# A change to a kernel

A Trainium2 kernel in raw Bass. Each change is traced through the code before it is run; then its result is given, and at the end why.

## The inputs

From the reference program:

~~~python
D_MODEL = 1024
BATCH = 1
SEQ = 512
DEPTH = 2
BLOCK = 128
EPS = 1e-6
HEAD_DIM = 64
SB_HEADS = 8
SW_HEADS = 8
SW_KV_HEADS = 2
SW_GROUP = SW_HEADS // SW_KV_HEADS
WINDOW = 128
SB_WIDTH = SB_HEADS * HEAD_DIM
SW_Q_WIDTH = SW_HEADS * HEAD_DIM
SW_KV_WIDTH = SW_KV_HEADS * HEAD_DIM
EVEN_SPLITS = [SB_WIDTH, SB_WIDTH, SB_WIDTH, SW_Q_WIDTH, SW_KV_WIDTH, SW_KV_WIDTH]
EVEN_IN_WIDTH = sum(EVEN_SPLITS)
EVEN_OUT_WIDTH = SB_WIDTH + SW_Q_WIDTH
REL_BUCKETS = 32
REL_MAX_DIST = 128
MLA_HEADS = 16
MLA_NOPE_DIM = 64
MLA_ROPE_DIM = 32
MLA_V_DIM = 64
MLA_Q_RANK = 384
MLA_KV_RANK = 256
MLA_DOWN_WIDTH = MLA_Q_RANK + MLA_KV_RANK + MLA_ROPE_DIM
ROPE_THETA = 10000.0
FFN_HIDDEN = -(-8 * D_MODEL // (3 * 256)) * 256
N_EVEN = (DEPTH + 1) // 2
N_ODD = DEPTH // 2
F32 = jnp.float32
DEPTH_2 = 1
MIX_DIM = D_MODEL
RWKV_HEADS = 8
RWKV_HEAD_DIM = 64
RWKV_DIM = RWKV_HEADS * RWKV_HEAD_DIM
LORA_W = 64
LORA_A = 64
LORA_G = 128
DIFF_HEADS = 4
DIFF_HEAD_DIM = 64
Q_BLOCK = 128
def setup_inputs(seed=0):
    out = dict(first_inputs(seed))
    for name, value in second_inputs(seed + 1).items():
        if name != "x":
            out[name + "_2"] = value
    return out
def setup_inputs(seed=0):
    import zlib
    import numpy as np
    out = dict(_drawn_inputs(seed))
    spreads = {}
    factors = {'even_sinks': 2.958,
     'mla_q_norm': 8.0,
     'mla_kv_norm': 7.014,
     'k_k_2': 8.0,
     'ln_x_b_2': 5.959,
     'lambda_q1_2': 4.301,
     'lambda_k1_2': 4.157,
     'lambda_q2_2': 5.789,
     'conv_b_2': 3.486}
    for name, (base, spread) in spreads.items():
        noise = np.random.default_rng([zlib.crc32(name.encode()), seed]).standard_normal(out[name].shape)
        drawn = base * np.exp(spread * noise) if base else spread * noise
        out[name] = __import__('jax').numpy.asarray(drawn.astype(out[name].dtype))
    for name, factor in factors.items():
        out[name] = (out[name] * factor).astype(out[name].dtype)
    return out
~~~

## The kernel

This version passes the check below. Parts that the changes do not touch are left out, as marked.

~~~python
from contextlib import ExitStack
import math
import numpy as np
import concourse.bass as bass
from concourse import mybir
F32 = mybir.dt.float32
F32R = mybir.dt.float32r
BF16 = mybir.dt.bfloat16
I32 = mybir.dt.int32
ACT = mybir.ActivationFunctionType
ALU = mybir.AluOpType
AX = mybir.AxisListType
P = 128
SEQ = 512
D = 1024
# ... lines 16 to 24 left out
CH = 64
NCH = SEQ // CH
LAM_INIT = 0.8 - 0.6
BL = 32
UW = 2048
CONST_COLS = {}
def constants():
# ... lines 32 to 34 left out
    def put(name, a):
        full = np.zeros((P, a.shape[1]), np.float32)
        full[: a.shape[0]] = a
        at = sum(c.shape[1] for c in cols)
# ... lines 39 to 82 left out
VECTORS = [("attn_norm", 16), ("ffn_norm", 16), ("final_norm", 8), ("ln_attn_pre_2", 8), ("ln_attn_post_2", 8),
# ... lines 84 to 87 left out
def units_of(stages, d):
    units = []
    def rows(w, k0, kt, n0, n):
        return w[k0 * P:(k0 + kt) * P, n0:n0 + n].rearrange("(t p) n -> p t n", p=P)
# ... lines 92 to 126 left out
    first = {}
    for n, (name, _) in enumerate(units):
# ... lines 129 to 137 left out
def build(nc, d, out, scratch, stages):
    units, first = units_of(stages, d)
# ... lines 140 to 155 left out
    with ExitStack() as ctx:
# ... lines 157 to 160 left out
        banks = ctx.enter_context(nc.psum_tensor("banks", [P, 8 * 512], F32))
        bank = [banks[:, 512 * i:512 * (i + 1)] for i in range(8)]
        nconst = d["const_cols"].shape[1]
        con = sb("con", [P, nconst])
# ... lines 165 to 171 left out
        with nc.sbuf_tensor("under_split", [P, 2 * KT * SEQ], F32) as under_split:
            pass
        XH = sb("XH", [P, KT, SEQ], F32R)
        XL = sb("XL", [P, KT, SEQ], F32R)
        w_raw = sb("w_raw", [P, 2, UW])
        w_hi = sb("w_hi", [P, 2, UW], F32R)
        w_lo = sb("w_lo", [P, 2, UW], F32R)
        ARENA = 101 * 256
        with nc.sbuf_tensor("under_arena", [P, ARENA], F32R) as under_arena:
            pass
        arena = sb("arena", [P, ARENA])
        def C(name):
            at, n = CONST_COLS[name]
            return con[:, at:at + n]
        ident = C("ident")
        taken = [0]
        def region(n, *shape):
            a = arena[:, taken[0]:taken[0] + n]
            taken[0] += n
            assert taken[0] <= ARENA, taken[0] * 4
            if len(shape) == 2:
                return a.rearrange("p (a b) -> p a b", b=shape[1])
            if len(shape) == 3:
                return a.rearrange("p (a b c) -> p a b c", b=shape[1], c=shape[2])
            if len(shape) == 4:
                return a.rearrange("p (a b c e) -> p a b c e", b=shape[1], c=shape[2], e=shape[3])
            return a
# ... lines 199 to 204 left out
        w_loaded = [sem("w_loaded0"), sem("w_loaded1")]
        w_hi_ready = sem("w_hi_ready")
# ... lines 207 to 277 left out
        ot_turned = sem("ot_turned")
        ot_hi = sem("ot_hi")
        ot_lo = sem("ot_lo")
# ... lines 281 to 348 left out
        gn_gate = sem("gn_gate")
# ... lines 350 to 352 left out
        taken[0] = 0
        NS = region(1024, 2, 512)
        NTMP = region(1024, 2, 512)
# ... lines 356 to 359 left out
        taken[0] = base0
        xtok = region(4096, ST, D)
        vrow = region(3 * P, 3, P)
        taken[0] = base0
# ... lines 364 to 386 left out
        QL_AT = [sb_at + 1280 + 512 * t for t in range(3)] + [1280]
        SBL_AT = [sb_at + 3072 + 1280 * i for i in range(3)] + [otok_at]
        def sb_tile(n, lower=False):
            at = (qa_at, ka_at)[n // 4] + 512 * (n % 4)
            if lower:
                at = QL_AT[n] if n < 4 else base0 + 512 * (n - 4)
# ... lines 393 to 399 left out
        taken[0] = base0
# ... lines 401 to 411 left out
        early_hi, early_lo = (under_arena[:, at:at + 1024].rearrange("p (a b) -> p a b", b=512) for at in early_at)
        taken[0] = base1
# ... lines 414 to 416 left out
        latent_at = taken[0]
        region(ST * D)
        PTm = arena[:, latent_at:latent_at + 4 * 512].rearrange("p (a b) -> p a b", b=512)
        pair_hi, pair_lo = (under_arena[:, latent_at + 2048 + 512 * i:latent_at + 2560 + 512 * i] for i in range(2))
# ... lines 421 to 425 left out
        assert taken[0] == early_at[1]
        taken[0] = base1
# ... lines 428 to 432 left out
        lora1 = region(SEQ)
        decay = region(4 * 4 * NCH, 4, 4, NCH)
        base2 = taken[0]
        qd = region(8 * SEQ, 8, SEQ)
        kd = region(8 * SEQ, 8, SEQ)
        vd = [NTMP[:, 0, :]] + [region(512) for _ in range(3)]
        taken[0] -= 3 * 512
# ... lines 440 to 446 left out
        wup = NTMP
        resets = NS[:, 0, :]
        taken[0] = base0
# ... lines 450 to 452 left out
        raw_a, raw_b = (w_raw[:, (first["mix_out"] + i) % 2, :] for i in range(2))
# ... lines 454 to 457 left out
        Xc = XTs
        otok_d = under_split[:, 6144:8192].rearrange("p (b a d) -> p a b d", b=4, a=4)
        outer = NS.rearrange("p a b -> p (a b)")
        taken[0] = base2
        KV = region(512, 2, 4, CH)
        KKtok = region(512, 2, 4, CH)
# ... lines 464 to 473 stand in the diff
        Aq = region(NCH * 4 * BL, NCH * 4, BL)
        VAtok = region(1024, 2, 2, 4, CH)
        taken[0] = base0
        Xi = region(1024, 2, 512)
        XiT = region(1024, 2, 512)
        sinks = small[:, 0:8]
# ... lines 480 to 484 left out
        wneg, wsum, wrinv = (small[:, at:at + 8].rearrange("p (a k) -> p a k", k=2) for at in (90, 106, 188))
# ... lines 486 to 506 left out
        def rwkv_tile(j):
            if j >= 12:
                return (lora0, lora1)[j - 12]
            return (rr, kk, vv)[j // 4][:, j % 4, :]
        c0 = vcol["conv_w_2"]
        def V3(i, c, tap, half):
            at = c0 + 44 * tap + 22 * half + c
            return vec[:, bass.ds(i * 2 + at, 1)]
        def VB(i, c, half):
            at = vcol["conv_b_2"] + 22 * half + c
            return vec[:, bass.ds(i * 2 + at, 1)]
        OT_TILES = {"even": 4, "mla": 8, "mix2": 4}
        OT_AT = {"even": 4, "mla": 0, "mix2": 4}
# ... lines 520 to 522 left out
        for half in range(2):
            ATT[f"mla{half}"] = dict(g0=24 * half, list=[(2 * p + e, i, tiles) for p in range(4)
                                                         for i, tiles in enumerate(causal_groups()) for e in range(2)])
# ... lines 526 to 530 left out
        ot_base = {}
# ... lines 532 to 615 left out
        read_of = units_read()
# ... lines 617 to 654 left out
        def compact(b, at=0):
            return pairs(bank[b][:, at:at + 4 * CH])
        def two_banks(b, at=0):
# ... lines 658 to 674 left out
        VAR, GATE = (4, 5), (6, 7)
# ... lines 676 to 679 left out
        EVEN_OUT = ((0, 7), (2, 2), (1, 7), (3, 2))
# ... lines 681 to 684 left out
        SBOFF = {0: 0, 1: 512, 3: 896, 2: 1024}
# ... lines 686 to 692 left out
        def _(sp):
            sp.dma_start(con[:, 0:2 * P], d["const_cols"][:, 0:2 * P]).then_inc(setup_loaded, 16)
            sp.dma_start(vrow[:, :, :], d["vec_rows"].rearrange("(a p) n -> p a n", p=P)).then_inc(setup_loaded, 16)
            def load(slot, src):
                kt, n = src.shape[1], src.shape[2]
                dst = w_raw[:, slot, 0:kt * n].rearrange("p (t n) -> p t n", n=n)
                sp.dma_start(dst, src).then_inc(w_loaded[slot], 16)
# ... lines 700 to 736 left out
            def half_unit(half):
                rows = slice(KT // 2 * half, KT // 2 * (half + 1))
# ... lines 739 to 743 left out
            sp.dma_start(*half_unit(1)).then_inc(w_loaded[0], 16)
# ... lines 745 to 747 left out
            sp.dma_start(con[:, 2 * P:nconst], d["const_cols"][:, 2 * P:nconst]).then_inc(consts_loaded, 16)
            u = 2
            while u < NU:
                stage = units[u][0]
                if stage.endswith("_up"):
                    gate, up, _ = ffn_weights(stage[:4])
# ... lines 754 to 771 left out
                else:
# ... lines 773 to 775 left out
                    if u == first["mix_out"] + 1:
                        sp.wait_ge(rw_t, NCH)
                    load_plain(u)
                    u += 1
            for t in range(ST):
                rows = slice(P * t, P * (t + 1))
                for n in range(2):
# ... lines 783 to 787 left out
                    sp.dma_start(out[0][rows, cols], fin[:, t, cols]).then_inc(stored, 16)
            sp.wait_ge(stored, 16 * 2 * ST)
        @block.gpsimd
        def _(pool):
# ... lines 792 to 822 left out
            for s in stages:
# ... lines 824 to 830 left out
                if s == "ffn2":
                    sum_squares("post")
                    at = vcol["ln_ffn_post_2"]
# ... lines 834 to 845 left out
                if s == "mix2":
# ... lines 847 to 853 left out
                    pool.dma_start(wup[0:64, 0, :], d["w_decay_up_2"][0]).then_inc(wup_loaded, 16)
                    pool.dma_start(wup[64:128, 0, :], d["w_iclr_up_2"][0]).then_inc(wup_loaded, 16)
                    pool.dma_start(wup[:, 1, :], d["w_gate_up_2"][0]).then_inc(wup_loaded, 16)
# ... lines 857 to 863 left out
                    pool.wait_ge(w_lo_ready, first["mix_out"])
# ... lines 865 to 867 left out
                    pool.wait_ge(*read_of[first["mix_out"] - 1])
# ... lines 869 to 911 left out
        def _(act):
# ... lines 913 to 919 left out
            def split(u):
                if u >= NU:
                    return
                act.wait_ge(w_loaded[u % 2], 16 * (u // 2 + 1))
                if u >= 2:
                    act.wait_ge(*read_of[u - 2])
                for to, frm in split_pieces(u, w_raw, w_hi):
                    last = act.activation(to, frm, ACT.Copy)
                last.then_inc(w_hi_ready, 1)
# ... lines 929 to 953 left out
            def turned_kept(k):
                act.wait_ge(turned, 10 + k + 1)
                act.activation(X[:, k, :], bank[TURN_BANK[k]][:, :], ACT.Copy).then_inc(turned_out, 1)
            def own_split(u):
                act.wait_ge(w_loaded[u % 2], 16 * (u // 2 + 1))
                act.wait_ge(gn_out, 4)
                act.wait_ge(rw_yc, NCH)
                act.activation(own_hi, w_raw[:, u % 2, :], ACT.Copy).then_inc(w_hi_ready, 1)
# ... lines 962 to 965 left out
            def attention(name, between=lambda n: None):
                A = ATT[name]
                groups, g0, h0 = A["list"], A["g0"], A["h0"]
                def evacuate(n):
                    g = g0 + n
                    h, gi, tiles = groups[n]
                    lo, hi = tiles[0][3], tiles[-1][3] + P * tiles[-1][2]
# ... lines 973 to 975 left out
                    act.activation(PTb[:, g % 2, lo:hi], bank[3 + g % 2][:, lo:hi], ACT.Copy).then_inc(at_pt, 1)
# ... lines 977 to 994 left out
            def latent_attention(half):
                A = ATT[f"mla{half}"]
                groups, g0 = A["list"], A["g0"]
                def evacuate(n):
                    g = g0 + n
                    h, gi, tiles = groups[n]
                    lo, hi = tiles[0][3], tiles[-1][3] + P * tiles[-1][2]
# ... lines 1002 to 1004 left out
                    act.activation(PTm[:, g % 4, lo:hi], bank[3 + g % 2][:, lo:hi], ACT.Copy).then_inc(at_pt, 1)
                def pair_high(p):
                    act.wait_ge(at_o, g0 + 6 * p + 6)
                    pp = 4 * half + p
                    act.activation(latent_pair(pp)[0], bank[5 + pp % 2][:, :], ACT.Copy).then_inc(ot_hi, 1)
# ... lines 1010 to 1027 left out
            def banded_attention():
                def evacuate(n):
# ... lines 1030 to 1033 left out
                    act.activation(PTw[:, n % 4, 0:2 * P * tiles], bank[n % 2][:, 0:2 * P * tiles],
                                   ACT.Copy).then_inc(wn_pt, 1)
# ... lines 1036 to 1054 left out
            def even_out_high(m):
                t, at = EVEN_OUT[m]
                act.wait_ge(wn_o, 8 if m < 2 else 16)
                act.activation(XH[:, 4 + t, :], bank[at][:, :], ACT.Copy).then_inc(ot_hi, 1)
# ... lines 1059 to 1068 left out
            def query_key_high(n):
                act.wait_ge(lin_free, lin_base["even"] + n + 1)
                act.activation(under_arena[:, sb_tile(n)], arena[:, sb_tile(n, True)], ACT.Copy).then_inc(sb_round, 1)
# ... lines 1072 to 1093 left out
            def out_pair(t):
                act.wait_ge(sb_o, 2 * t + 2)
                if t == 3:
                    act.wait_ge(*read_of[first["even_out"] - 1])
                act.activation(sb_out(t)[0], bank[SBOUT][:, :], ACT.Copy).then_inc(sb_ohi, 1)
# ... lines 1099 to 1113 left out
            def even():
                high("even", 0)
                act.wait_ge(w_first, 16)
                act.activation(w_hi[:, 0, 0:1024], w_raw[:, 0, 0:1024], ACT.Copy).then_inc(w_hi_ready, 1)
                for k in range(1, 4):
                    high("even", k)
                act.wait_ge(w_loaded[0], 16)
                act.activation(w_hi[:, 0, 1024:2048], w_raw[:, 0, 1024:2048], ACT.Copy).then_inc(w_hi_ready, 1)
# ... lines 1122 to 1142 left out
            def ffn_hidden_split(s, u0, j):
                for c in range(2):
                    k = 2 * j + c
                    to = XH[:, k % 4, :] if j else early_hi[:, c, :]
                    act.activation(to, hid[:, k, :], ACT.Copy).then_inc(hs_hi, 1)
            def ffn(s):
# ... lines 1149 to 1151 left out
                def up_high(i, last=False):
                    act.wait_ge(w_loaded[(u0 + 1) % 2], i * 16 + 16 * ((u0 + 1) // 2 + 1))
                    if isinstance(i, int) and not last:
                        act.wait_ge(*read_of[u0 - 1])
                    else:
                        act.wait_ge(u_ready, i * 2 + h0)
                    act.activation(w_hi[:, (u0 + 1) % 2, :], w_raw[:, (u0 + 1) % 2, :], ACT.Copy).then_inc(w_hi_ready, 1)
                def body(i):
# ... lines 1160 to 1171 left out
                    else:
                        act.wait_ge(w_loaded[u0 % 2], i * 16 + 16 * (u0 // 2 + 2))
                        act.wait_ge(g_ready, i * 2 + (h0 + 2))
                        act.activation(w_hi[:, u0 % 2, :], w_raw[:, u0 % 2, :], ACT.Copy).then_inc(w_hi_ready, 1)
# ... lines 1176 to 1204 left out
                with act.Fori(0, 4) as i:
                    for c in range(2):
                        slot = (u0 + c) % 2
                        act.wait_ge(w_loaded[slot], i * 16 + 16 * ((u0 + 2 + c) // 2 + 1))
                        act.wait_ge(w_used, i * 2 + (used_base[s] + 1 + c))
                        act.activation(w_hi[:, slot, :], w_raw[:, slot, :], ACT.Copy).then_inc(w_hi_ready, 1)
                        for e in range(2):
                            act.activation(XH[:, 2 * c + e:2 * c + e + 1, :],
                                           hid[:, bass.ds(i * 4 + (4 + 2 * c + e), 1), :], ACT.Copy).then_inc(hs_hi, 1)
# ... lines 1214 to 1233 left out
            def mla():
# ... lines 1235 to 1247 left out
                for k in range(3):
                    act.wait_ge(xh_free, xh_freed["mla"] + k + 1)
                    act.activation(XH[:, k, :], cq[:, k, :], ACT.Copy, scale=gain_of("q", k)).then_inc(norm_hi, 1)
                reciprocal_root("q", to=rstd1)
                L += 6
                for half in range(2):
                    for u in tok_units(f"mla_q{half}"):
                        split(u + 1)
                        for t in range(4):
                            h = 4 * (u - first[f"mla_q{half}"]) + t
                            act.wait_ge(lin_ready, L + h + 1)
                            act.activation(qc[0:64, h, :], bank[(L + h) % 4][0:64, :], ACT.Copy).then_inc(lin_act, 1)
# ... lines 1260 to 1262 left out
                        if half == 0 and u == first["mla_q0"]:
                            for i in range(2):
                                act.wait_ge(kv_normed, i + 1)
                                act.wait_ge(xh_free, xh_freed["mla"] + 3 + i + 1)
                                act.activation(XH[:, 3 + i, :], cq[:, 3 + i, :], ACT.Copy).then_inc(norm_hi, 1)
                    L += 8
                    for u in tok_units(f"mla_kv{half}"):
                        split(u + 1)
                        for t in range(4):
                            act.wait_ge(lin_ready, L + t + 1)
                            act.activation(kc[0:64, 2 * t, :], bank[(L + t) % 4][0:64, :], ACT.Copy).then_inc(lin_act, 1)
                    if half == 0:
                        act.wait_ge(krope_ready, 1)
                        act.activation(kc[64:128, :, :], krope[64:128, :].unsqueeze(1).broadcast_to([64, 8, SEQ]),
                                       ACT.Copy).then_inc(krope_spread, 1)
# ... lines 1278 to 1280 left out
            def mix2():
# ... lines 1282 to 1304 left out
                act.activation(lora1, lora1, ACT.Sigmoid).then_inc(rw_lora, 1)
# ... lines 1306 to 1334 left out
                act.activation(fac[:, :, 0:NCH - 1], facl[:, :, 0:NCH - 1], ACT.Exp, scale=-DS)
                act.wait_ge(rw_rk, 4)
                attention("diff")
                def inner_rows(first, last):
                    for h in range(2):
                        m = act.activation(Aq[quarter(2 * h), 4 * first:4 * last, :],
                                           Ak[quarter(2 * h), 4 * first:4 * last, quarter(1)], ACT.Copy)
# ... lines 1342 to 1344 left out
                inner_rows(1, NCH)
                def off_diagonal(c):
# ... lines 1347 to 1349 left out
                    for h in range(2):
                        r = quarter(2 * h + 1)
                        m = act.activation(Toff[r, :, :], pairs(off_block(c)[r, :]), ACT.Copy, scale=-1.0)
                    m.then_inc(rw_tl, 1)
                def values_by_token(c):
                    act.wait_ge(rw_turn, 2 * c + 1)
                    if c >= 2:
# ... lines 1357 to 1362 stand in the diff
                def diff_out(t):
                    act.wait_ge(ot_turned, turn_base["mix2"] + t + 1)
                    act.activation(diff_part(XH, t), diff_turned, ACT.Copy, scale=subg).then_inc(ot_hi, 1)
                keys_by_token(0)
                values_by_token(0)
                off_diagonal(0)
                for c in range(NCH):
# ... lines 1370 to 1372 left out
                    act.activation(by_pair(Pn), two_banks(0), ACT.Copy, scale=-1.0).then_inc(rw_pc, 1)
                    if 1 <= c <= 4:
                        diff_out(c - 1)
                    act.wait_ge(rw_u, c + 1)
                    if c >= 1:
                        act.wait_ge(rw_y, c)
                    act.activation(U, compact(1, 4 * CH), ACT.Copy).then_inc(rw_uc, 1)
                    if c == 0:
# ... lines 1381 to 1392 stand in the diff
                    act.activation(NS[:, t % 2, :], vv[:, t, :], ACT.Square).then_inc(gn_sq, 1)
                def group_rstd(t):
                    act.wait_ge(gn_var, t + 1)
                    if t >= 2:
                        act.wait_ge(gn_out, t - 1)
                    link(act.activation(XiT[:, t % 2, :], bank[VAR[t % 2]][:, :], ACT.Ln, scale=1.0 / 64,
                                        bias=epsb[:, 3:4]))
                    act.activation(XiT[:, t % 2, :], XiT[:, t % 2, :], ACT.Exp, scale=-0.5).then_inc(gn_rstd, 1)
                def group_high(t):
                    act.wait_ge(gn_out, t + 1)
                    act.activation(XH[:, t, :], Xi[:, t % 2, :], ACT.Copy).then_inc(gn_hi, 1)
                act.wait_ge(rw_yc, NCH)
# ... lines 1405 to 1413 left out
                for u in tok_units("mix_out"):
                    split(u + 1)
                    for t in range(2):
                        mean_square("post", 2 * (u - first["mix_out"]) + t)
                        if t == 0 and u == tok_units("mix_out")[-1]:
# ... lines 1419 to 1423 left out
            for s in stages:
                {"even": even, "mla": mla, "mix2": mix2}.get(s, lambda: ffn(s))()
        @block.vector
        def _(dve):
# ... lines 1428 to 1432 left out
            def split(u):
                if u >= NU:
                    return
                dve.wait_ge(w_hi_ready, units_split(u + 1))
                for (to, frm), (hi, _) in zip(split_pieces(u, w_raw, w_lo), split_pieces(u, w_raw, w_hi)):
                    last = dve.tensor_tensor(to, frm, hi.bitcast(F32), ALU.subtract)
                last.then_inc(w_lo_ready, 1)
            def low(name, p):
                k = tile_at(name, p)
                dve.wait_ge(norm_hi, split_base[name] + p + 1)
                dve.scalar_tensor_tensor(XL[:, k, :], X[:, k, :], gain_of(name, k), XH[:, k, :].bitcast(F32),
                                         ALU.mult, ALU.subtract).then_inc(norm_lo, 1)
# ... lines 1445 to 1503 left out
            def banded_attention():
                def maxima(n):
                    pair, i, tiles, _ = banded_keys(n)
# ... lines 1507 to 1531 left out
            def even_out_low(m):
                t, at = EVEN_OUT[m]
                dve.wait_ge(ot_hi, ot_base["even"] + m + 1)
                dve.tensor_tensor(XL[:, 4 + t, :], bank[at][:, :], XH[:, 4 + t, :].bitcast(F32),
                                  ALU.subtract).then_inc(ot_lo, 1)
# ... lines 1537 to 1542 left out
            def two_parts(h, piece):
# ... lines 1544 to 1546 left out
                at, to = sp_high[h % 2] + lo, SBL_AT[h % 4] + lo
                link(dve.tensor_copy(under_arena[:, at:at + n], SBL[h % 4][:, lo:lo + n]))
                dve.tensor_tensor(under_arena[:, to:to + n], SBL[h % 4][:, lo:lo + n],
                                  under_arena[:, at:at + n].bitcast(F32), ALU.subtract).then_inc(sb_sp, 1)
            def query_key_low(n):
                dve.wait_ge(sb_round, n + 1)
                dve.tensor_tensor(under_arena[:, sb_tile(n, True)], arena[:, sb_tile(n, True)], under_arena[:, sb_tile(n)].bitcast(F32),
                                  ALU.subtract).then_inc(sb_rest, 1)
            def out_pair_low(t):
                dve.wait_ge(sb_ohi, t + 1)
                hi, lo = sb_out(t)
                dve.tensor_tensor(lo, bank[SBOUT][:, :], hi.bitcast(F32), ALU.subtract).then_inc(sb_olo, 1)
# ... lines 1559 to 1579 left out
            def even():
                for f in range(KT):
# ... lines 1582 to 1585 left out
                    if f == 1:
                        dve.wait_ge(w_hi_ready, 1)
# ... lines 1588 to 1590 left out
                    if f == 4:
                        dve.wait_ge(w_hi_ready, 2)
# ... lines 1593 to 1595 left out
                for u in tok_units("even_qkv"):
# ... lines 1597 to 1632 left out
                    if j == 0:
# ... lines 1634 to 1641 left out
                        at = vcol["final_norm"]
                        dve.tensor_scalar(gain1c, vec[:, at:at + KT], 1.0 / 32, None, ALU.mult)
                        at2 = vcol["ln_attn_pre_2"]
                        dve.tensor_tensor(gain12, vec[:, at:at + KT], vec[:, at2:at2 + KT], ALU.mult).then_inc(gains_ready, 1)
# ... lines 1646 to 1694 left out
            def hidden_split(j):
                for c in range(2):
                    k = 2 * j + c
                    hi, to = (XH[:, k % 4, :], XL[:, k % 4, :]) if j else (early_hi[:, c, :], early_lo[:, c, :])
                    dve.wait_ge(hs_hi, hs_count[0] + 1)
                    dve.tensor_tensor(to, hid[:, k, :], hi.bitcast(F32), ALU.subtract).then_inc(hs_lo, 1)
                    hs_count[0] += 1
            hs_count = [0]
            def ffn(s):
# ... lines 1704 to 1706 left out
                def up_low(i):
                    dve.wait_ge(w_hi_ready, units_split(i * 2 + (u0 + 2)))
                    a = (u0 + 1) % 2
                    dve.tensor_tensor(w_lo[:, a, :], w_raw[:, a, :], w_hi[:, a, :].bitcast(F32),
                                      ALU.subtract).then_inc(w_lo_ready, 1)
                def up_low_next(i):
                    dve.wait_ge(w_hi_ready, units_split(i * 2 + (u0 + 3)))
                    a = u0 % 2
                    dve.tensor_tensor(w_lo[:, a, :], w_raw[:, a, :], w_hi[:, a, :].bitcast(F32),
                                      ALU.subtract).then_inc(w_lo_ready, 1)
# ... lines 1717 to 1769 left out
                with dve.Fori(0, 4) as i:
                    for c in range(2):
                        slot = (u0 + c) % 2
                        dve.wait_ge(w_hi_ready, units_split(i * 2 + (u0 + 3 + c)))
                        dve.tensor_tensor(w_lo[:, slot, :], w_raw[:, slot, :], w_hi[:, slot, :].bitcast(F32),
                                          ALU.subtract).then_inc(w_lo_ready, 1)
                        for e in range(2):
                            j = 2 * c + e
                            dve.wait_ge(hs_hi, i * 4 + (hs0 + j + 1))
                            dve.tensor_tensor(XL[:, j:j + 1, :], hid[:, bass.ds(i * 4 + (4 + j), 1), :],
                                              XH[:, j:j + 1, :].bitcast(F32), ALU.subtract).then_inc(hs_lo, 1)
# ... lines 1781 to 1870 left out
            def latent_attention(half):
# ... lines 1872 to 1893 left out
                def pair_low(p):
                    pp = 4 * half + p
                    hi, lo = latent_pair(pp)
                    dve.wait_ge(ot_hi, ot_base["mla"] + pp + 1)
                    dve.tensor_tensor(lo, bank[5 + pp % 2][:, :], hi.bitcast(F32), ALU.subtract).then_inc(ot_lo, 1)
# ... lines 1899 to 1906 left out
            def mla():
# ... lines 1908 to 1937 left out
                for half in range(2):
                    for u in tok_units(f"mla_q{half}"):
# ... lines 1940 to 1952 left out
                        if half == 0 and u == first["mla_q0"]:
                            for n in range(2):
                                dve.wait_ge(norm_hi, split_base["kv"] + n + 1)
                                dve.tensor_tensor(XL[:, 3 + n, :], cq[:, 3 + n, :], XH[:, 3 + n, :].bitcast(F32),
                                                  ALU.subtract).then_inc(norm_lo, 1)
# ... lines 1958 to 1974 left out
            def mix2():
# ... lines 1976 to 2019 left out
                def value(j):
                    at = 256 * (j // 4)
# ... lines 2022 to 2069 left out
            def own_split(u):
                dve.wait_ge(w_hi_ready, units_split(u + 1))
                dve.tensor_tensor(own_lo, w_raw[:, u % 2, :], own_hi.bitcast(F32), ALU.subtract).then_inc(w_lo_ready, 1)
# ... lines 2073 to 2086 left out
            def decays(t):
# ... lines 2088 to 2096 left out
                dve.tensor_tensor(RT[:, 0, :], RT[:, 4, :], sgw[:, t, :], ALU.subtract).then_inc(rw_d, 1)
# ... lines 2098 to 2110 left out
            def rwkv_chunks(difference, squared, square_sum):
# ... lines 2112 to 2129 left out
                def diff_low(t):
                    dve.wait_ge(ot_turned, turn_base["mix2"] + t + 1)
                    dve.wait_ge(ot_hi, ot_base["mix2"] + t + 1)
                    dve.scalar_tensor_tensor(diff_part(XL, t), diff_turned, subg, diff_part(XH, t).bitcast(F32),
                                             ALU.mult, ALU.subtract).then_inc(ot_lo, 1)
# ... lines 2135 to 2149 left out
                for c in range(NCH):
                    if c >= 1:
                        added(c - 1)
                    if c + 1 < NCH:
# ... lines 2154 to 2161 left out
                        if c == 0:
                            dve.tensor_tensor(by_pair(new), two_banks(2), by_pair(rate), ALU.mult).then_inc(rw_st, 1)
                        else:
                            link(dve.tensor_tensor(by_pair(new), by_pair(S[:, c % 2, :, :]), two_banks(2), ALU.add))
                            dve.tensor_tensor(new, new, rate, ALU.mult).then_inc(rw_st, 1)
                        inverse(c + 1)
# ... lines 2168 to 2175 stand in the diff
                    dve.wait_ge(gn_rstd, t + 1)
                    if t >= 2:
                        dve.wait_ge(gn_hi, t - 1)
                    link(dve.scalar_tensor_tensor(y, y, V("ln_x_w_2", t), XiT[:, t % 2, :], ALU.mult, ALU.mult))
                    dve.wait_ge(gn_gate, t + 1)
                    dve.scalar_tensor_tensor(Xi[:, t % 2, :], y, V("ln_x_b_2", t), bank[GATE[t % 2]][:, :],
                                             ALU.add, ALU.mult).then_inc(gn_out, 1)
                def low(t):
                    dve.wait_ge(gn_hi, t + 1)
                    dve.tensor_tensor(XL[:, t, :], Xi[:, t % 2, :], XH[:, t, :].bitcast(F32), ALU.subtract)\
                       .then_inc(gn_lo, 1)
                dve.wait_ge(rw_yc, NCH)
# ... lines 2188 to 2199 left out
            dve.tensor_copy(identR[:, :], ident).then_inc(setup_ready, 1)
# ... lines 2201 to 2203 left out
            for s in stages:
                {"even": even, "mla": mla, "mix2": mix2}.get(s, lambda: ffn(s))()
        @block.tensor
        def _(pe):
# ... lines 2208 to 2212 left out
            def columns(name, src=rstd):
                pe.wait_ge(rstd_ready, norm_use[name] + 1)
                for s in range(ST):
                    m = pe.transpose(bank[5][:, P * s:P * (s + 1)], src[:, P * s:P * (s + 1)], ident)
                m.then_inc(rcol_turned, 1)
            def feature_tile(u, kt, n, cols, M, x0, L, first_k=True, last_k=True, release=False, to=None):
                hi, lo = wv(u, n, kt)
                to = L % 4 if to is None else to
                for k in range(kt):
                    for j, (w, x) in enumerate(((hi, XH), (hi, XL), (lo, XH))):
# ... lines 2223 to 2227 left out
            def feature_pair(u, n, cols, L, name):
                hi, lo = wv(u, n, KT)
# ... lines 2230 to 2238 left out
            def token_tile(u, kt, n, cols, N, x0, s, L, to=None):
                hi, lo = wv(u, n, kt)
# ... lines 2241 to 2246 left out
            def late_unit(u, cols, L):
                hi, lo = wv(u, 256, KT)
# ... lines 2249 to 2258 left out
            def unit(u):
                pe.wait_ge(w_lo_ready, u + 1)
# ... lines 2261 to 2326 left out
            def latent_attention(half, L):
# ... lines 2328 to 2351 left out
                def values(n):
# ... lines 2353 to 2356 left out
                    if gi == 0 and pp >= 2:
                        pe.wait_ge(ot_lo, ot_base["mla"] + pp - 1)
# ... lines 2359 to 2384 left out
            def banded_attention():
# ... lines 2386 to 2396 left out
                def values(n):
                    pair, i, tiles, _ = banded_keys(n)
# ... lines 2399 to 2401 left out
                    if n == 8:
                        pe.wait_ge(ot_lo, ot_base["even"] + 2)
# ... lines 2404 to 2427 left out
            def out_rows(n, k, to=None, release=False):
                hi, lo = wv(first["even_out"] + n // 2, 256, KT)
# ... lines 2430 to 2437 left out
            def fill_rows(step):
                for n, k in EVEN_FILL.get(step, ()):
                    if n == 0 and k < 4:
                        pe.wait_ge(sb_olo, k + 1)
                    if n == 0 and k == 4:
                        pe.wait_ge(ot_lo, ot_base["even"] + 2)
# ... lines 2444 to 2446 left out
            def even_out(L):
# ... lines 2448 to 2451 left out
                pe.wait_ge(ot_lo, ot_base["even"] + 3)
                out_rows(0, 5)
                pe.wait_ge(ot_lo, ot_base["even"] + 4)
# ... lines 2455 to 2488 left out
            def suffix(h):
                for piece, keys in enumerate(((3, 2, 1), (0,))):
                    pe.wait_ge(sb_sp, 2 * h + piece + 1)
                    for j in keys:
                        bk, c = SBANK[j]
                        o = bank[SBSET[h % 2][bk]]
                        for e in range(3, j - 1, -1):
                            n, at = SEQ - P * e, SBOFF[e]
# ... lines 2497 to 2561 left out
            def even():
# ... lines 2563 to 2574 left out
                for u in tok_units("even_qkv"):
# ... lines 2576 to 2578 left out
                    if j == 0:
                        hi, lo = wv(u, 256, KT)
# ... lines 2581 to 2584 left out
                        pe.wait_ge(w_hi_ready, 1)
# ... lines 2586 to 2606 left out
                    if j == 1:
                        pe.wait_ge(w_hi_ready, units_split(u + 1))
# ... lines 2609 to 2639 left out
            def ffn(s):
                name = s if s != "ffn2" else "fpre"
                u0, h0 = first[s + "_up"], hid_base[s]
                def first_pair():
                    pe.wait_ge(w_lo_ready, u0 + 1)
                    hi, lo = wv(u0, 256, KT)
# ... lines 2646 to 2685 left out
                def pair(i, part):
                    pe.wait_ge(w_lo_ready, i * 2 + (u0 + part + 1))
                    for c in range(2):
# ... lines 2689 to 2696 left out
                        hi, lo = wv(u0 + part, 256, KT)
# ... lines 2698 to 2720 left out
                def down_unit(slot, stop, ready):
                    hi, lo = wv(slot, D, 2)
# ... lines 2723 to 2735 left out
                def first_down():
                    hi, lo = wv(u0, D, 2)
# ... lines 2738 to 2763 left out
            def latent_out(L):
                for u in tok_units("mla_out"):
                    unit(u)
                    hi, lo = wv(u, 256, KT)
                    for t in range(2):
# ... lines 2769 to 2771 left out
                        for n, pp in enumerate(range(KT) if first_tile else LATENT_OUT):
                            if first_tile and pp >= 6:
                                pe.wait_ge(ot_lo, ot_base["mla"] + pp + 1)
# ... lines 2775 to 2832 left out
            def mix2():
# ... lines 2834 to 2880 left out
                last_values = rwkv_chunks()
                group_norm(L, last_values)
                linear("mix_out", L + 2, skip=1)
# ... lines 2884 to 2895 left out
            def lora_up():
                pe.wait_ge(rw_lora, 1)
                pe.wait_ge(wup_loaded, 48)
                for n in range(8):
# ... lines 2900 to 2902 left out
                    r = slice(64 * part, 64 * part + 64)
                    pe.matmul(bank[PRE[n]][:, :], wup[r, 0, P * t:P * (t + 1)], lora0[r, :],
# ... lines 2905 to 2911 left out
            def inner(i):
                if i == 1:
                    pe.wait_ge(rw_ak, 1)
                pe.wait_ge(rw_keys, 2 * i + 2)
                for c in range(NCH):
                    for r in range(2):
                        for t in (2 * i, 2 * i + 1):
                            m = pe.matmul(bank[ABANK[token_slot(t, r)]][token_side(t), chunk(c)], aa[side(r), t, chunk(c)],
# ... lines 2920 to 2928 stand in the diff
                def key_rate(c, r):
                    for t in range(4):
                        m = pe.matmul(bank[5][token_side(t), part(token_slot(t, r))], aa[side(r), t, chunk(c)],
                                      KRr[side(r), t, chunk(c)], start=True, stop=True)
                    return m
                def key_key(c, t, r):
                    return pe.matmul(bank[4][token_side(t), part(token_slot(t, r), P)].rearrange("p (a b) -> p a b", a=2),
# ... lines 2936 to 2938 left out
                def turn_values():
                    for i in range(2):
                        pe.transpose(bank[6][:, part(i, P)], Tc[:, 1, part(i, P)], ident)
                    for i in range(2):
                        m = pe.transpose(bank[6][:, part(2 + i, P)], Tc[:, 2, part(i, P)], ident)
                    m.then_inc(rw_turn, 1)
                def turn_keys(c):
                    at = 4 * CH if c else 0
                    for i in range(2):
                        m = pe.transpose(bank[0 if c else 3][:, at + P * i:at + P * (i + 1)],
                                         Tc[:, 0, part(i, P)], ident)
# ... lines 2950 to 3025 left out
                def diff_kept(t):
                    pe.wait_ge(ot_lo, ot_base["mix2"] + t + 1)
# ... lines 3028 to 3050 left out
                for c in range(NCH):
# ... lines 3052 to 3101 left out
                    if c + 2 < NCH:
                        pe.wait_ge(rw_am, 2 * c + 3)
                    for t in range(4):
                        if c + 2 < NCH:
# ... lines 3106 to 3119 left out
                def last_values():
                    pe.wait_ge(pe_link, 2)
                    c = NCH - 1
                    for t in range(4):
                        out_state(c, t, 1)
                    for t in (1, 3):
                        out_values(c, t)
                        m = out_update(c, t)
                    m.then_inc(rw_y, 1)
                return last_values
            def group_norm(L, last_values):
                u = first["mix_out"]
                hi, lo = wv(u, 256, KT)
# ... lines 3133 to 3140 stand in the diff
                        pe.wait_ge(gn_rstd, t - 1)
                    pe.matmul(bank[VAR[t % 2]][:, :], C("half_ones"), NS[:, t % 2, :], start=True, stop=True)\
                      .then_inc(gn_var, 1)
                def rows(k, start=False, stop=False):
                    for t in range(2):
                        for j, (w, x) in enumerate(((hi, XH), (hi, XL), (lo, XH))):
                            m = pe.matmul(bank[(L + t) % 4][:, :], w[:, k, P * t:P * (t + 1)], x[:, k, :],
# ... lines 3148 to 3168 stand in the diff
            pe.wait_ge(setup_ready, 1)
            for j in range(5):
                pe.matmul(bank[2][:, 0:2 * P], sq_acc[:, 0:P], sq_acc[:, 0:2 * P], start=True, stop=True)
            pe.wait_ge(setup_loaded, 32)
            for j in range(3):
                m = pe.transpose(bank[0][:, P * j:P * (j + 1)], vrow[:, j, :], ident)
            m.then_inc(turned, 1)
            for s in stages:
                {"even": even, "mla": mla, "mix2": mix2}.get(s, lambda: ffn(s))()
# ... lines 3178 to 3182 left out
def kernel(**inputs):
# ... lines 3184 to 3187 left out
    rows = [np.asarray(inputs[n]).reshape(-1, P) for n, _ in VECTORS]
    rows.append(np.zeros((3 * P - sum(r.shape[0] for r in rows), P), np.float32))
    arrays["vec_rows"] = np.concatenate(rows)
# ... lines 3191 to 3201 left out
~~~

## The check

Each version is built for the chip and then run in the instruction-level simulator with its race detector on. The run must end, and the outputs must be finite and agree with the reference within bounds. A version can fail by a data race, a semaphore race, a deadlock, NaN or inf, wrong values, a read of memory that it has not written, or a refusal by the build. The simulator fills memory that was never written with NaN and refuses most reads of bytes that still belong to an earlier tile.

## Change 1, to the kernel above

~~~diff
--- before.py
+++ after.py
@@ -464,10 +464,14 @@
         Tc = region(3 * 4 * CH, 3, 4 * CH)
         Toff = region(4 * BL, 4, BL)
         bonus_in = region(4 * CH, 4, CH)
+        gate_parts = [taken[0] + 512 * i for i in range(3)]
         taken[0] = base2 + 4096
         late_xt = region(2048)
         AR = region(1024, 2, 2, 4 * CH)
         S = region(512, 2, 4, CH)
+        gate_parts.append(taken[0])
+        region(512)
+        lora_hi, lora_lo, up_hi, up_lo = (under_arena[:, at:at + 512] for at in gate_parts)
         XTbd = [x.rearrange("p (a b) -> p a b", b=P) for x in (under_split[:, 4096:6144], late_xt)]
         Pn, U = (NS[:, i, 0:4 * CH].rearrange("p (a b) -> p a b", b=CH) for i in range(2))
         taken[0] = base0
@@ -1357,6 +1361,14 @@
                         act.wait_ge(rw_y, c - 1)
                     act.activation(VAtok[:, c % 2, :, :, :].rearrange("p a t d -> p (a t d)"), bank[6][:, :],
                                    ACT.Copy).then_inc(rw_tok, 1)
+                def split_half(u, h):
+                    half = slice(UW // 2 * h, UW // 2 * (h + 1))
+                    if h == 0:
+                        act.wait_ge(w_loaded[u % 2], 16 * (u // 2 + 1))
+                        act.wait_ge(*read_of[u - 2])
+                    m = act.activation(w_hi[:, u % 2, half], w_raw[:, u % 2, half], ACT.Copy)
+                    if h == 1:
+                        m.then_inc(w_hi_ready, 1)
                 def keys_by_token(c):
                     act.wait_ge(rw_turn, 2 * c + 2)
                     act.activation(KKtok[:, c % 2, :, :], turned_keys(c), ACT.Copy).then_inc(rw_tok, 1)
@@ -1381,12 +1393,15 @@
                         act.wait_ge(sub_sum, 1)
                         link(act.activation(ssd, ssd, ACT.Ln, scale=1.0 / 128, bias=epsb[:, 1:2]))
                         act.activation(ssd, ssd, ACT.Exp, scale=-0.5).then_inc(sub_rstd, 1)
-                    if c == NCH - 1:
-                        split(first["mix_out"])
                     if c + 1 < NCH:
                         off_diagonal(c + 1)
                         keys_by_token(c + 1)
                         values_by_token(c + 1)
+                    if c in (4, 5):
+                        to, frm = ((lora_hi, lora1), (up_hi, wup[:, 1, :]))[c - 4]
+                        act.activation(to, frm, ACT.Copy).then_inc(ot_hi, 1)
+                    if c in (5, 6):
+                        split_half(first["mix_out"], c - 5)
                 def group_square(t):
                     if t >= 2:
                         act.wait_ge(gn_var, t - 1)
@@ -2168,8 +2183,13 @@
                         by_rates(c + 1)
                         if c < 4:
                             diff_scaled(c)
+                        if c in (5, 6):
+                            n = c - 5
+                            to, frm, hi = ((lora_lo, lora1, lora_hi), (up_lo, wup[:, 1, :], up_hi))[n]
+                            dve.wait_ge(ot_hi, ot_base["mix2"] + 5 + n)
+                            dve.tensor_tensor(to, frm, hi.bitcast(F32), ALU.subtract).then_inc(ot_lo, 1)
+                split(first["mix_out"])
                 added(NCH - 1)
-                split(first["mix_out"])
             def group_norm():
                 def finish(t):
                     y = vv[:, t, :]
@@ -2920,9 +2940,6 @@
                                           KRk[side(r), t, chunk(c)], start=True, stop=True)
                         if c == NCH - 1:
                             m.then_inc(rw_a, 1)
-            def fill(n, b=1):
-                for _ in range(n):
-                    pe.matmul(bank[b][:, :], ident, con[:, 0:512], start=True, stop=True)
             def rwkv_chunks():
                 def part(t, n=CH):
                     return slice(n * t, n * (t + 1))
@@ -3133,8 +3150,11 @@
                 def gate(t):
                     if t >= 2:
                         pe.wait_ge(gn_out, t - 1)
-                    pe.matmul(bank[GATE[t % 2]][:, :], wup[:, 1, P * t:P * (t + 1)], lora1,
-                              start=True, stop=True).then_inc(gn_gate, 1)
+                    if t == 0:
+                        pe.wait_ge(ot_lo, ot_base["mix2"] + 6)
+                    for j, (w, x) in enumerate(((up_hi, lora_hi), (up_hi, lora_lo), (up_lo, lora_hi))):
+                        m = pe.matmul(bank[GATE[t % 2]][:, :], w[:, P * t:P * (t + 1)], x, start=(j == 0), stop=(j == 2))
+                    m.then_inc(gn_gate, 1)
                 def variance(t):
                     pe.wait_ge(gn_sq, t + 1)
                     if t >= 2:
@@ -3148,21 +3168,21 @@
                                           start=(start and j == 0), stop=(stop and j == 2))
                         if stop:
                             m.then_inc(lin_ready, 1)
+                last_values()
                 gate(0)
-                last_values()
+                unit(u)
+                rows(4, start=True)
+                variance(0)
                 pe.wait_ge(rw_yc, NCH)
                 gate(1)
-                variance(0)
                 variance(1)
-                unit(u)
-                rows(4, start=True)
                 rows(5)
+                rows(6)
                 variance(2)
                 gate(2)
-                rows(6)
+                rows(7)
                 variance(3)
                 gate(3)
-                rows(7)
                 for k in range(4):
                     pe.wait_ge(gn_lo, k + 1)
                     rows(k, stop=(k == 3))
~~~

### Trace

1. The diff, hunk by hunk.
 - Layout: three 512-column slots after `bonus_in`, one after `S`, viewed through `under_arena` as `lora_hi, lora_lo, up_hi, up_lo`.
 - Scalar: `split_half`, two halves of `w_hi[:, u % 2]` with one `w_hi_ready` increment.
 - Scalar loop: `split` at c=7 goes; `lora_hi` at c=4 and `up_hi` at c=5 bump `ot_hi`; halves at c=5 and 6.
 - Vector: `lora_lo` and `up_lo` at c=5 and 6, waiting on `ot_hi` and bumping `ot_lo`; `split` moves ahead of `added(NCH - 1)`.
 - Tensor: `fill` removed; `gate` becomes three matmuls in bank 6 or 7; `group_norm` reordered.

2. Do the new slots collide with named regions? From base2: `KV` 0..512, `KKtok` ..1024, `Tc` 768 wide to 1792, `Toff` 128 to 1920, `bonus_in` 256 to 2176. The slots are 2176, 2688 and 3200, ending at 3712, below the 4096 where `late_xt` begins. Then `late_xt` ..6144, `AR` ..7168, `S` ..7680, and the fourth slot 7680..8192. `vd` begins at 8192, after `qd` and `kd`. The extra `region(512)` stays inside space that `kd` already occupied, so the assert holds, and `taken[0] = base0` follows, so later regions do not shift.

3. Are old `qd` and `kd` bytes still being read? The slots overlay `qd` heads 4 to 7 and `kd` head 7. Their use is the differential attention, and ACT runs `attention("diff")` before the chunk loop, evacuating the score results by semaphore. The first write comes at c=4 on ACT, and the Vector writes follow ACT through `ot_hi`. Other aliases in left-out lines cannot be judged.

4. Are the sources live? `lora1` lies before base2 and is written by ACT's `Sigmoid`; the PE waits `rw_lora`. `wup[:, 1, :]` is `NTMP[:, 1, :]`; `NTMP[:, 0, :]` is reused, as `vd[0]`. The old gate read both later than the new copies do, so their contents last. The DMA landed before the PE's `wup_loaded, 48`, and ACT is behind PE results derived from it. Each hi slot is written by ACT before Vector reads it, and each lo slot by Vector before PE reads it.

5. Counts on `ot_hi`, relative to the base: `diff_out(c - 1)` runs at c=1..4, giving 4 by the time c=4 reaches its tail. `lora_hi` makes 5 and `up_hi` at c=5 makes 6. Vector at c=5 waits `5 + 0` and reads `lora_hi`; at c=6 it waits `5 + 1` and reads `up_hi`. Its block is under `c + 1 < NCH`, which includes c=6. All increments come from one engine's FIFO.

6. Counts on `ot_lo`: four `diff_low` plus two gives 6, the value awaited by `gate(0)`. Could the earlier `diff_kept` waits be met by the new increments? The `diff_low` call sites are left out; either way 6 covers all of them before `rows(4)`. The base for "mix2" counts earlier stages, and `ffn2` has no entry, so `OT_TILES` at 4 harms no later consumer.

7. Does `split_half` preserve the handshake? h=0 at c=5 waits for `w_loaded` and `read_of[u - 2]`, then copies columns 0..1024; h=1 at c=6 copies 1024..2048 and increments once. The old `split` also incremented once. Vector waits `units_split(u + 1)` before subtracting, so it sees both halves. The Trainium skill states that the Scalar queue is strict FIFO.
 The load of `first["mix_out"]` is issued ahead of the printed `rw_t, NCH` wait, which concerns only the next unit. Three left-out lines stand before it and are not guessed at.

8. Can Vector's earlier `split` deadlock? Vector finishes c=7, with `added(6)` done, then waits for ACT's end of c=6. ACT there needs the chunk-7 off-diagonal, keys and values, and `rw_y >= 6`. None of these needs `added(7)`. ACT's c=7 and `last_values` go on without Vector, and then `added(7)` can run. Similarly, the Vector waits at c=5 and 6 sit after `inverse` and `by_rates`, so ACT's preceding iteration has its inputs. No cycle appears.

9. Are `w_hi` and `w_lo` of that slot live during the chunks? `own_hi` exists for the unit of the other slot. The mix_out slot was written by ACT before the last chunk's end already. No printed reader is exposed.

10. Group norm: `last_values()`, `gate(0)`, `unit(u)`, `rows(4, start=True)`, `variance(0)`, then the `rw_yc` wait. Does `rows(4)` hit a bank Vector still reads in `added(7)`? `rows` uses `(L + t) % 4`, banks 0 to 3. The retained wait stands before `gate(1)`, whose bank is 7, which fits an output in bank 7. Banks 0 and 1 carried the `Pn` and `U` products, evacuated by ACT under `rw_pc` and `rw_uc` before `last_values` can use them; banks 2 and 3 fed the state at c=6. The code of `added` is left out, so the output bank is inferred, a residual risk.

11. `gate(0)` writes bank 6. Its last printed reader is `values_by_token(7)`, which `rw_tok` reports, and the chunk-7 matmuls need `VAtok`. `variance(0)` in bank 4 waits `gn_sq`, and ACT's square follows `rw_yc, NCH`; that needs `rw_y` from `last_values`, already issued. So placing it before the explicit wait neither races nor blocks.

12. Later trips: `variance(2)` waits `gn_rstd >= 1`, `gate(2)` waits `gn_out >= 1`; both products precede in the pipeline. `rows(5..7)` only continue the group begun at k=4, ending at k=3; gates and variances use other banks, so no `start` clears the partial sums.

13. Gate arithmetic: hi·hi + hi·lo + lo·hi drops only lo·lo. The operands are F32R tiles written with rounding by ACT and Vector, `[128,128]` by `[128,512]`, output 512 fp32 in one bank, start on j=0 and stop on j=2, increment on the last. Legal, and accurate like the other split products.

14. `fill`: no printed line calls it and the diff removes no call. Remaining calls could stand only in left-out lines.

15. Forecast: no printed line shows a fault. The riskiest new access is `rows(4)` before `rw_yc`; the `rw_pc`/`rw_uc` evacuations and the wait kept in front of bank 7 close it as far as the print allows. A pass is expected, with a data race as the main alternative.

Verdict before the run: it passes the check (chance of passing: 77 in 100).

### Result

The version passed the check.

## Why change 1 passed

A near version failed with a data race:

~~~text
PsumBankConflict: PSUM bank conflict (core 0): DVE READ(banks) and the earlier Activation READ(banks) both use PSUM bank 2, partitions 0-31, and nothing orders them: the earlier instruction is Activation instruction #760 and engine DVE is only synchronized with Activation instructions through #758.
Prior Instruction I-2530 : ACT Activation wait:S[ot_turned]>=4 out=[dt.float32r@XH_set+3584:[[4096, 128], [1, 512]]] in=[dt.float32@banks_set+1280:[[4096, 128], [512, 2], [1, 256]], 0, dt.float32@small_set+158:[[200, 128], [1, 1]], 0] func=ActivationFunctionType.Copy  update:S[ot_hi]++1
[cut]
~~~

From that version to this one:

~~~diff
--- before.py
+++ after.py
@@ -1398,6 +1398,6 @@
                         keys_by_token(c + 1)
                         values_by_token(c + 1)
-                    if c in (3, 4):
-                        to, frm = ((lora_hi, lora1), (up_hi, wup[:, 1, :]))[c - 3]
+                    if c in (4, 5):
+                        to, frm = ((lora_hi, lora1), (up_hi, wup[:, 1, :]))[c - 4]
                         act.activation(to, frm, ACT.Copy).then_inc(ot_hi, 1)
                     if c in (5, 6):
@@ -2184,6 +2184,6 @@
                         if c < 4:
                             diff_scaled(c)
-                        if c in (4, 5):
-                            n = c - 4
+                        if c in (5, 6):
+                            n = c - 5
                             to, frm, hi = ((lora_lo, lora1, lora_hi), (up_lo, wup[:, 1, :], up_hi))[n]
                             dve.wait_ge(ot_hi, ot_base["mix2"] + 5 + n)
~~~

The place where it could most easily break is the shared semaphore `ot_hi`. `diff_low(t)` on Vector waits `ot_base["mix2"] + t + 1`, so `diff_low(3)` needs count 4 to mean `diff_out(3)`. Scalar runs `diff_out(c - 1)` at c=1..4, and `if c in (4, 5):` puts `lora_hi` at the tail of c=4, after `diff_out(3)`. The counts are therefore 1 to 4 for `diff_out`, 5 for `lora_hi` and 6 for `up_hi`; Vector's `+ 5 + n` at c=5 and 6 matches.

The near version had `if c in (3, 4):`. There `lora_hi` took count 4 and `diff_out(3)` count 5, so Vector's wait for 4 was met one copy early. The message names Activation #760, waiting `S[ot_turned]>=4`, writing `XH_set+3584` (tile 7) and bumping `ot_hi`: that is `diff_out(3)`. Vector was synchronized only through #758, likely `lora_hi`. The Vector reader's own line is cut; likely it is `diff_low(3)`, reading `diff_turned` in bank 2.

The rule that a count must identify its producer comes from the code. The conflict of two reads in one bank is in the message, and the Trainium skill's PSUM page agrees. The near version on a chip: not run.

The trace in hindsight. The forecast was right. Step 5 decided it: "giving 4 by the time c=4 reaches its tail", then 5 and 6, is the order that keeps `diff_low(3)` sound. It did not ask whether the new increments could meet `diff_low`'s own waits on `ot_hi`; step 6 put that question only to `ot_lo`, and step 15 ranked `rows(4)` as the main risk instead. 

Steps 3, 6, 7, 9, 10 and 14 rested partly on left-out lines. Step 9's reading of `own_hi` and step 10's output bank are guesses. The pass settles, for the simulator, the doubts over the slot overlays, `rows(4)` before `rw_yc`, and the removed `fill`.

To carry over. When new increments join a semaphore that other code already counts, list all increments in issue order and check each old wait, as well as the new ones, still names its own producer.
